# A change to a kernel

A Trainium2 kernel in raw Bass. Each change is traced through the code before it is run; then its result is given, and at the end why.

## The inputs

From the reference program:

~~~python
D_MODEL = 1024
BATCH = 1
SEQ = 512
DEPTH = 2
N_MIXERS = 2
GRID_W = 64
N_MEM = 256
MEM_HEADS = 4
MEM_DH = 64
MEM_W = MEM_HEADS * MEM_DH
NA_HEADS = 12
NA_DH = 64
NA_W = NA_HEADS * NA_DH
WIN_H_MAX = 8
WIN_W = 16
ML_HEADS = 4
ML_DH = 192
ML_W = ML_HEADS * ML_DH
CONV_K = 5
CHUNK = 128
MIX_W = NA_W + MEM_W
N_EXPERTS = 16
N_GROUPS = 4
EXPERTS_PER_GROUP = N_EXPERTS // N_GROUPS
TOP_K = 2
D_EXPERT = 512
MOE_BLOCK = 128
ALPHA = (2 * DEPTH) ** 0.25
BETA = (8 * DEPTH) ** -0.25
LN_EPS = 1e-5
DEPTH_2 = 1
MLA_HEADS = 8
MLA_Q_RANK = 384
MLA_KV_RANK = 256
MLA_NOPE_DIM = 128
MLA_ROPE_DIM = 64
MLA_V_DIM = D_MODEL // MLA_HEADS
ROPE_THETA = 10000.0
Q_BLOCK = 128
DIL_GROUPS = ((128, 1), (512, 4), (2048, 16))
DIL_HEADS = 8
DIL_HEAD_DIM = D_MODEL // DIL_HEADS
N_DIL_HEADS = len(DIL_GROUPS) * DIL_HEADS
REL_BUCKETS = 32
REL_MAX_DIST = 1024
EC_CAPACITY_FACTOR = 2
D_FF_EXPERT = 2 * D_MODEL
N_BRANCHES = 2
NORM_EPS = 1e-6
NEG_INF = -1e30
D_IN = sum(SPLIT_SIZES)
def setup_inputs(seed=0):
    out = dict(first_inputs(seed))
    for name, value in second_inputs(seed + 1).items():
        if name != "x":
            out[name + "_2"] = value
    return out
def setup_inputs(seed=0):
    import zlib
    import numpy as np
    out = dict(_drawn_inputs(seed))
    spreads = {}
    factors = {'mem_ln_g': 5.458,
     'mem_ln_b': 3.253,
     'na_rpb': 5.494,
     'ml_norm_g': 2.85,
     'ml_skip': 4.491,
     'b_ada_2': 4.335,
     'g_norm_mix_2': 8.0,
     'g_q_lat_2': 8.0,
     'g_kv_lat_2': 8.0,
     'w_uq_2': 3.076,
     'rel_bias_2': 3.039,
     'g_norm_ffn_2': 7.894,
     'g_final_2': 2.785}
    for name, (base, spread) in spreads.items():
        noise = np.random.default_rng([zlib.crc32(name.encode()), seed]).standard_normal(out[name].shape)
        drawn = base * np.exp(spread * noise) if base else spread * noise
        out[name] = jnp.asarray(drawn.astype(out[name].dtype))
    for name, factor in factors.items():
        out[name] = (out[name] * factor).astype(out[name].dtype)
    return out
~~~

## The kernel

This version passes the check below. Parts that the changes do not touch are left out, as marked.

~~~python
import math
from contextlib import ExitStack, contextmanager
import numpy as np
import concourse.bass as bass
from concourse import mybir
F32 = mybir.dt.float32
I32 = mybir.dt.int32
U32 = mybir.dt.uint32
ALU = mybir.AluOpType
ACT = mybir.ActivationFunctionType
AX = mybir.AxisListType
ds = bass.ds
P = 128
S = 512
NT = S // P
D = 1024
KD = D // P
# ... lines 18 to 22 left out
GRID_W = 64
# ... lines 24 to 28 left out
WIN_W = 16
# ... lines 30 to 37 left out
MOE_ROWS, MOE_BLOCKS = 96, 26
# ... lines 39 to 44 left out
CAP = 2 * S // N_EXP
# ... lines 46 to 53 left out
    def sem(self, name):
        s = self.nc.alloc_semaphore(f"{self.name}_{name}")
        self.sems.append(s)
        return s
@contextmanager
def stage(nc, name):
    st = Stage(nc, name)
# ... lines 61 to 64 left out
def ring_loop(eng, n, body, unroll=2):
    whole = n // unroll
# ... lines 67 to 69 left out
    elif whole > 1:
        with eng.Fori(0, whole) as i:
# ... lines 72 to 77 left out
def job(W, col0, n_chunks, cw, xT, kp, n_tok, dest, mode, M=P, tok=None, sb=None, add=None, func=ACT.Copy, scale=1.0):
# ... lines 79 to 88 left out
def turn_job(rows, cuts, ident, ready):
    return dict(mode="turn", n=1, G=len(cuts), rows=rows, cuts=cuts, ident=ident, ready=ready, sb=True, add=None, w=None)
# ... lines 91 to 103 left out
def gemms(nc, name, jobs, side=None, order=None, slots=2, after=None, ahead=None, held=None, begun=0):
# ... lines 105 to 110 left out
    with stage(nc, name) as st:
# ... lines 112 to 118 left out
        stored = [st.sem(f"stored{r}") for r in range(2)]
        extra = side(st, evicted, first_tile) if side else None
        last = after(st) if after else None
# ... lines 122 to 126 left out
        with nc.Block() as block:
            @block.sync
            def _(sp):
# ... lines 130 to 140 left out
                if ahead:
# ... lines 142 to 144 left out
                    for r in range(2):
                        sp.wait_ge(stored[r], 16 * len(kept[r::2]))
                    ahead[1](sp)
            @block.tensor
            def _(pe):
                for n, (jb, j) in enumerate(chunks):
# ... lines 151 to 156 left out
                    for g in range(jb["G"]):
# ... lines 158 to 161 left out
                        if jb["mode"] == "turn":
                            lo, wd, dst, scale = jb["cuts"][g]
                            for u in range(NT):
                                mm = nc.tensor.transpose(bank[0:wd, u * P:(u + 1) * P], jb["rows"][:, u, lo:lo + wd],
# ... lines 166 to 186 left out
            def _(act):
                for n, (jb, j) in enumerate(chunks):
                    if jb["sb"] is None:
                        m = saved.index(n)
                        if m >= 2:
                            act.wait_ge(stored[m % 2], 16 * (m // 2))
                    if extra:
                        extra.scalar(act, n)
                    for g in range(jb["G"]):
                        t = first_tile[n] + g
                        act.wait_ge(bank_ready, t + 1)
                        if jb["mode"] == "turn":
                            lo, wd, dst, scale = jb["cuts"][g]
# ... lines 200 to 213 left out
            def _(pool):
                for n, (jb, j) in enumerate(chunks):
# ... lines 216 to 218 left out
                    if jb["sb"] is None:
# ... lines 220 to 229 left out
                        pool.dma_start(out, src).then_inc(stored[m % 2], 16)
                    if extra:
                        extra.pool(pool, n)
                    if last and n == last["chunk"]:
                        for r in range(2):
                            if m >= r:
                                pool.wait_ge(stored[r], 16 * len(range(r, m + 1, 2)))
                        last["issue"](pool)
                for r in range(2):
                    if len(saved) > r:
                        pool.wait_ge(stored[r], 16 * len(range(r, len(saved), 2)))
# ... lines 241 to 246 left out
def prologue(nc, a, x, xT, memT, condT, ident, strict, ones, iota, pidx, weights):
    MT = N_MEM // P
    with stage(nc, "pro") as st:
        it, pi = st.sb("it", [P, P], I32), st.sb("pi", [P, 1], I32)
        m = st.sb("mem", [P, MT, D])
        rows, gb, sg = st.sb("rows", [2 * KD, P]), st.sb("gb", [P, 2 * KD]), st.sb("sg", [P, KD])
# ... lines 253 to 260 left out
        with nc.Block() as block:
            @block.sync
            def _(sp):
# ... lines 264 to 268 left out
                sp.dma_start(rows[0:KD, :], a["mem_ln_g"].rearrange("(k p) -> k p", p=P)).then_inc(gb_in, 16)
                sp.dma_start(rows[KD:2 * KD, :], a["mem_ln_b"].rearrange("(k p) -> k p", p=P)).then_inc(gb_in, 16)
# ... lines 271 to 278 left out
            def _(pe):
# ... lines 280 to 289 left out
                nc.tensor.transpose(mp[0][:, 0:2 * KD], rows[:], ident[0:2 * KD, 0:2 * KD]).then_inc(gb_turned, 1)
# ... lines 291 to 343 left out
def pair_attention(nc, name, ident, jobs, clear=None):
# ... lines 345 to 351 left out
    with stage(nc, name) as st:
# ... lines 353 to 367 left out
        with nc.Block() as block:
            @block.sync
            def _(sp):
                for m, (n, jb, p) in enumerate(loads):
# ... lines 372 to 376 left out
                    if m >= NB - 1:
                        e = len(loads) - NB + 1
                        for rows in zero_rows[len(zero_rows) * (m - NB + 1) // e:len(zero_rows) * (m - NB + 2) // e]:
                            sp.dma_start(rows, z[:]).then_inc(cleared, 16)
# ... lines 381 to 505 left out
def closing(nc, name, x, xT, ident, norms, W=None, moe=None, alpha=1.0, gate=None, h=None, router=None, fetch=None):
# ... lines 507 to 512 left out
    with stage(nc, name) as st:
# ... lines 514 to 519 left out
        part = [st.sb(f"part{r}", [P, 512]) for r in range(2)] if gate is not None else None
        rows = [[st.sb(f"row{n}{t}", [P, D]) for t in range(NT)] for n in range(2)] if moe else None
# ... lines 522 to 536 left out
        last = len(norms) - 1
# ... lines 538 to 542 left out
        with nc.Block() as block:
# ... lines 544 to 604 left out
            def _(dve):
                V = nc.vector
                def resid(t):
                    if moe:
                        dve.wait_ge(got[t], 32)
                        dve.wait_ge(scaled, t + 1)
                        V.scalar_tensor_tensor(rows[0][t][:], rows[1][t][:], moe["wB"][:, t:t + 1], rows[0][t][:], ALU.mult, ALU.add)
                        V.drain()
                        V.scalar_tensor_tensor(x[:, t, :], x[:, t, :], alpha, rows[0][t][:], ALU.mult, ALU.add)
                    for q in range(2):
                        cut = slice(q * 512, (q + 1) * 512)
                        if W is not None:
# ... lines 617 to 620 left out
                            else:
                                if t == 0 and q == 0:
                                    dve.wait_ge(vec_in, 16 * n_vec)
                                V.tensor_mul(part[q][:], o_ps[t % 2][q][:], gt[:, cut]).then_inc(bank_taken, 1)
                                V.drain()
                                V.tensor_add(x[:, t, cut], x[:, t, cut], part[q][:])
# ... lines 627 to 681 left out
            def _(act):
                def weigh(t):
                    if moe:
                        act.wait_ge(got[t], 32)
                        nc.scalar.activation(rows[0][t][:], rows[0][t][:], ACT.Copy, scale=moe["wA"][:, t:t + 1]).then_inc(scaled, 1)
# ... lines 687 to 718 left out
            def _(pool):
                if moe:
                    pool.wait_ge(idx_ready, 1)
                    for t in range(NT):
                        for n in range(2):
                            pool.indirect_dma_start(out=rows[n][t][:], out_offset=None, in_=moe["y"],
# ... lines 725 to 757 left out
        acc, thr, over = st.sb("acc", [P, NT + 1, E]), st.sb("thr", [P, Q]), st.sb("over", [P, E, Q])
# ... lines 759 to 852 left out
                V.drain()
                V.tensor_tensor_scan(ends[:], nb[:], ones[:, 0:E], 0.0, ALU.add, ALU.add)
                V.drain()
                V.scalar_tensor_tensor(starts[:], ends[:], 1.0, nb[:], ALU.subtract, ALU.subtract)
                V.drain()
                V.scalar_tensor_tensor(pos[:], starts[:].unsqueeze(1).to_broadcast([P, NT, E]), float(MOE_ROWS),
                                       cm[:, 0:NT * E].rearrange("p (t e) -> p t e", e=E), ALU.mult, ALU.add)
                V.drain()
                V.tensor_mul(tmp[:], oh[0][:], pos[:])
                V.tensor_mul(eq[:], oh[1][:], pos[:])
                V.drain()
                V.tensor_reduce(posA[:], tmp[:], AX.X, ALU.add)
                V.tensor_reduce(posB[:], eq[:], AX.X, ALU.add)
                V.drain()
                V.tensor_copy(idx[0][:], posA[:])
                V.tensor_copy(idx[1][:], posB[:])
                wide = [P, NT, MOE_ROWS]
                row_no = iota[:, 0:MOE_ROWS].unsqueeze(1).to_broadcast(wide)
                V.tensor_tensor(oneh[:], row_no, posA[:].unsqueeze(2).to_broadcast(wide), ALU.is_equal)
                V.tensor_tensor(at_b[:], row_no, posB[:].unsqueeze(2).to_broadcast(wide), ALU.is_equal)
                V.drain()
                V.tensor_add(oneh[:], oneh[:], at_b[:])
                V.tensor_tensor(below[:], iota[:, 0:B].unsqueeze(2).to_broadcast([P, B, E]),
                                ends[:].unsqueeze(1).to_broadcast([P, B, E]), ALU.is_ge)
                V.drain()
                V.tensor_reduce(bl[:], below[:], AX.X, ALU.add)
                V.drain()
                V.tensor_scalar(blk_e[:, 0:B], bl[:], float(E - 1), None, ALU.min)
                V.drain()
                V.tensor_scalar(bl[:, 0:B // 2], iota[:, 0:B // 2], 2.0, ends[:, E - 1:E], ALU.mult, ALU.is_lt)
                V.drain()
                V.tensor_reduce(nbl[:], bl[:, 0:B // 2], AX.X, ALU.add)
                V.drain()
                V.tensor_scalar(blk_e[:, B:B + 1], nbl[:], 1.0, None, ALU.subtract)
def moe_load(sp, w, w_ready, weights, n, e):
    sp.dma_start(w[n][:], weights[n][ds(e, 1)].rearrange("a (k p) n -> p (a k) n", p=P)).then_inc(w_ready[n], 16)
def moe_experts(nc, name, x, ident, sbr, idx, oneh, slots_dram, weights, y_dram, w, w_ready):
    blk_e = sbr[4]
    KF = D_EXP // P
    MB, MAIN, TAIL = MOE_ROWS, 64, 32
    lo, hi = slice(0, MAIN), slice(MAIN, P)
    last = MOE_BLOCKS // 2 - 1
    with stage(nc, name) as st:
        xs = [st.sb(f"xs{r}", [MB, D]) for r in range(2)]
        xs_ready = [st.sem(f"xs_ready{r}") for r in range(2)]
        xg = [st.sb(f"xg{r}", [P, KD, MB]) for r in range(2)]
        sig, up, hid = ([st.sb(f"{n}{r}", [MAIN, D_EXP]) for r in range(2)] for n in ("sig", "up", "hid"))
        tsig, tup, thid = ([st.sb(f"{n}{r}", [MAIN, D_EXP // 2]) for r in range(2)] for n in ("tsig", "tup", "thid"))
        hT = [st.sb(f"hT{r}", [P, KF, MB]) for r in range(2)]
        yb = [st.sb(f"y{r}", [P, 512]) for r in range(2)]
        ytb = [st.sb(f"yt{r}", [P, 256]) for r in range(2)]
        x_ps, h_ps = st.ps("x_ps"), st.ps("h_ps")
        gu_ps = [st.ps(f"gu_ps{r}") for r in range(2)]
        tgu_ps = [st.ps(f"tgu_ps{r}", (P, 256)) for r in range(2)]
        y_ps, ty_ps = st.ps("y_ps"), st.ps("ty_ps", (P, 256))
        turned, xg_copied = st.sem("turned"), st.sem("xg_copied")
        main_ready, tail_ready = st.sem("main_ready"), st.sem("tail_ready")
        act_main, act_tail = st.sem("act_main"), st.sem("act_tail")
# ... lines 911 to 917 stand in the diff
            @block.sync
            def _(sp):
                def rows(b, r):
                    sp.dma_start(xs[r][:], slots_dram[ds(b * MB, MB), :]).then_inc(xs_ready[r], 16)
                def load_pair(i):
                    e = [sp.value_load(blk_e[0:1, ds(2 * i + 2 + r, 1)], min_val=0, max_val=N_EXP - 1) for r in range(2)]
                    for r in range(2):
                        sp.wait_ge(turned, 4 * i + 2 * r + 3)
                        rows(2 * i + 2 + r, r)
                        sp.wait_ge(tail_ready, 2 * i + r + 3)
                        moe_load(sp, w[r], w_ready[r], weights, 0, e[r])
                        moe_load(sp, w[r], w_ready[r], weights, 1, e[r])
                    for r in range(2):
                        sp.wait_ge(down_ready, 2 * i + r + 3)
                        moe_load(sp, w[r], w_ready[r], weights, 2, e[r])
                n1 = pairs_less_one(sp)
                second = sp.value_load(blk_e[0:1, 1:2], min_val=0, max_val=N_EXP - 1)
# ... lines 935 to 943 stand in the diff
                    bank = (x_ps, h_ps)[h]
                    for c in range(4):
                        for t in range(NT):
                            mm = nc.tensor.matmul(bank[:, c * MB:(c + 1) * MB], x[:, t, (4 * h + c) * P:(4 * h + c + 1) * P],
                                                  oneh[:, t, :], start=(t == 0), stop=(t == NT - 1))
                    mm.then_inc(turned, 1)
                def turn_x(b, r, i, h):
                    if h == 0:
                        pe.wait_ge(xs_ready[r], 16 * i + 16)
                    pe.wait_ge(xg_copied, 2 * b + h + 1)
                    for c in range(4):
                        mm = nc.tensor.transpose(x_ps[:, c * MB:(c + 1) * MB], xs[r][:, (4 * h + c) * P:(4 * h + c + 1) * P],
                                                 ident[0:MB, 0:MB])
                    mm.then_inc(turned, 1)
                def gate_up(i, r):
                    b = 2 * i + r
                    pe.wait_ge(xg_copied, 2 * b + 3)
                    for n in range(2):
                        pe.wait_ge(w_ready[r][n], 16 * i + 16)
                    pe.wait_ge(hid_main, b + 1)
                    for k in range(KD):
                        for n, part in enumerate((lo, hi)):
                            mm = nc.tensor.matmul(gu_ps[r][part, :], xg[r][:, k, 0:MAIN],
                                                  w[r][n][:, k * D_EXP:(k + 1) * D_EXP], start=(k == 0), stop=(k == KD - 1))
                    mm.then_inc(main_ready, 1)
                def gate_up_tail(i, r):
                    b = 2 * i + r
                    pe.wait_ge(hid_tail, b + 1)
                    for k in range(KD):
                        for q in range(4):
                            n, c0 = q // 2, k * D_EXP + q % 2 * 256
                            mm = nc.tensor.matmul(tgu_ps[r][q * TAIL:(q + 1) * TAIL, :], xg[r][:, k, MAIN:MB],
                                                  w[r][n][:, c0:c0 + 256], start=(k == 0), stop=(k == KD - 1))
                    mm.then_inc(tail_ready, 1)
                def turn_h(i, r):
                    b = 2 * i + r
                    pe.wait_ge(hid_main, b + 3)
                    pe.wait_ge(hT_ready, b + 1)
                    for f in range(KF):
                        nc.tensor.matmul(h_ps[:, f * MAIN:(f + 1) * MAIN], hid[r][:, f * P:(f + 1) * P],
                                         ident[0:MAIN, 0:MAIN], start=True, stop=True)
                    pe.wait_ge(hid_tail, b + 3)
                    for c in range(2):
                        c0 = (KF + c) * MAIN
                        mm = nc.tensor.matmul(h_ps[:, c0:c0 + MAIN], thid[r][:, c * P:(c + 1) * P], ident[0:MAIN, 0:MAIN],
                                              start=True, stop=True)
                    mm.then_inc(hT_ps_ready, 1)
                def down(i, r):
                    b = 2 * i + r
                    pe.wait_ge(hT_ready, b + 2)
                    pe.wait_ge(w_ready[r][2], 16 * i + 16)
                    pe.wait_ge(y_copied, b + 1)
                    for f in range(KF):
                        for h, part in enumerate((lo, hi)):
                            c0 = f * D + h * 512
                            nc.tensor.matmul(y_ps[part, :], hT[r][:, f, 0:MAIN], w[r][2][:, c0:c0 + 512],
                                             start=(f == 0), stop=(f == KF - 1))
                    for f in range(KF):
                        for q in range(4):
                            c0 = f * D + q * 256
                            mm = nc.tensor.matmul(ty_ps[q * TAIL:(q + 1) * TAIL, :], hT[r][:, f, MAIN:MB],
                                                  w[r][2][:, c0:c0 + 256], start=(f == 0), stop=(f == KF - 1))
                    mm.then_inc(down_ready, 1)
                def body(i, more):
                    gate_up(i, 0)
                    turn_x(2 * i + 1, 1, i, 0)
                    gate_up_tail(i, 0)
                    turn_x(2 * i + 1, 1, i, 1)
                    gate_up(i, 1)
                    gate_up_tail(i, 1)
                    turn_h(i, 0)
                    if more:
                        turn_x(2 * i + 2, 0, i, 0)
                    down(i, 0)
                    if more:
                        turn_x(2 * i + 2, 0, i, 1)
                    turn_h(i, 1)
                    down(i, 1)
                n1 = pairs_less_one(pe)
                first_x(0)
                first_x(1)
                with pe.Fori(0, n1) as i:
                    body(i, True)
                body(n1, False)
            @block.vector
            def _(dve):
                V = nc.vector
                dve.sem_inc(hid_main, 2)
                dve.sem_inc(hid_tail, 2)
                dve.sem_inc(hT_ready, 1)
                n1 = pairs_less_one(dve)
                def hidden(i, r):
                    b = 2 * i + r
                    dve.wait_ge(act_main, b + 1)
                    V.tensor_mul(sig[r][:], sig[r][:], gu_ps[r][lo, :])
                    V.drain()
                    V.tensor_mul(hid[r][:], sig[r][:], up[r][:]).then_inc(hid_main, 1)
                    dve.wait_ge(act_tail, b + 1)
                    V.tensor_mul(tsig[r][:], tsig[r][:], tgu_ps[r][lo, :])
                    V.drain()
                    V.tensor_mul(thid[r][:], tsig[r][:], tup[r][:]).then_inc(hid_tail, 1)
                def turn(i, r):
                    dve.wait_ge(hT_ps_ready, 2 * i + r + 1)
                    V.tensor_copy(hT[r][:, :, 0:MAIN], h_ps[:, 0:KF * MAIN].rearrange("p (f s) -> p f s", s=MAIN))
                    V.tensor_copy(hT[r][:, :, MAIN:MB].rearrange("p (h c) s -> p h c s", c=2),
                                  h_ps[:, KF * MAIN:(KF + 2) * MAIN].rearrange("p (c h s) -> p h c s", c=2, h=2))
                    V.drain().then_inc(hT_ready, 1)
                def body(i):
                    hidden(i, 0)
                    hidden(i, 1)
                    turn(i, 0)
                    turn(i, 1)
                with dve.Fori(0, n1) as i:
                    body(i)
                body(n1)
            @block.scalar
            def _(act):
                act.sem_inc(xg_copied, 1)
                act.sem_inc(turned, 1)
# ... lines 1063 to 1070 stand in the diff
                    nc.scalar.activation(xg[r][:, 4 * h:4 * h + 4, :].rearrange("p c s -> p (c s)"), bank[:, 0:4 * MB],
                                         ACT.Copy).then_inc(xg_copied, 1)
                def main(i, r):
                    act.wait_ge(main_ready, 2 * i + r + 1)
                    nc.scalar.activation(sig[r][:], gu_ps[r][lo, :], ACT.Sigmoid)
                    nc.scalar.activation(up[r][:], gu_ps[r][hi, :], ACT.Copy).then_inc(act_main, 1)
                def tail(i, r):
                    act.wait_ge(tail_ready, 2 * i + r + 3)
                    nc.scalar.activation(tsig[r][:], tgu_ps[r][lo, :], ACT.Sigmoid)
# ... lines 1080 to 1094 stand in the diff
                    tail(i, 0)
                    copy_x(2 * i + 1, 1, 1)
                    main(i, 1)
                    tail(i, 1)
                    if more:
                        copy_x(2 * i + 2, 0, 0)
                    rows_out(i, 0)
                    if more:
                        copy_x(2 * i + 2, 0, 1)
# ... lines 1104 to 1115 stand in the diff
                    for n in range(2):
# ... lines 1117 to 1122 stand in the diff
    with nc.sbuf_tensor(f"escore{i}", [P, NT, N_EXP], F32) as escore:
        closing(nc, f"mix{i}", x, xT, ident, [ln(a["ln_g"][i, 0], a["ln_b"][i, 0])], W=a["w_out"][i], alpha=ALPHA,
                router=(a["router_w"], escore, ACT.Exp, -1.0))
        with ExitStack() as c:
            w = [[c.enter_context(nc.sbuf_tensor(f"moe{i}_w{n}{r}", [P, KD * D_EXP], F32)) for n in range(3)] for r in range(2)]
            w_ready = [[nc.alloc_semaphore(f"moe{i}_w_ready{n}{r}") for n in range(3)] for r in range(2)]
            idx = [c.enter_context(nc.sbuf_tensor(f"moe{i}_idx{n}", [P, NT], U32)) for n in range(2)]
            oneh = c.enter_context(nc.sbuf_tensor(f"moe{i}_oneh", [P, NT, MOE_ROWS], F32))
            route(nc, f"route{i}", escore, a["router_b"], sbr, idx, oneh, strict, ones, iota, weights, w[0], w_ready[0])
            moe_experts(nc, f"moe{i}", x, ident, sbr, idx, oneh, slots, weights, y_dram, w, w_ready)
            nc.clear_and_free_semaphores(w_ready[0] + w_ready[1])
            nc.all_engine_barrier()
    closing(nc, f"exp{i}", x, xT, ident, norms, alpha=ALPHA, h=h,
            moe=dict(posA=sbr[0], posB=sbr[1], wA=sbr[2], wB=sbr[3], y=y_dram))
def memory_pairs(memq, mk, mv, xT):
    return pjob(MEM_HEADS // 2, lambda p, u: memq[:, p, u * P:(u + 1) * P], lambda p, u, part: mk[part, p, :],
                lambda h, u, c: mv[:, c, h * MEM_DH:(h + 1) * MEM_DH],
                lambda p, hf, o: (xT[:, NA_W // P + p, hf * 256:(hf + 1) * 256], o), MEM_DH ** -0.5)
def build(nc, a, out):
    def dram(name, shape, dt=F32):
        return nc.dram_tensor(name, list(shape), dt, kind="Internal").ap()
    with ExitStack() as ctx:
        def sb(name, shape, dt=F32):
            return ctx.enter_context(nc.sbuf_tensor(name, list(shape), dt))
        x, xT = sb("x", [P, NT, D]), sb("xT", [P, KD, S])
        ident, strict, ones, iota = (sb(n, [P, P]) for n in ("ident", "strict", "ones", "iota"))
        pidx = sb("pidx", [P, 1])
        sbr = [sb(n, [P, NT]) for n in ("posA", "posB", "wA", "wB")] + [sb("blk_e", [P, MOE_BLOCKS + 1], I32)]
        cst = (ident, strict, ones, iota, pidx)
        held = ctx.enter_context(ExitStack())
        mk, mv, memq = (held.enter_context(nc.sbuf_tensor(n, [P, 2, w], F32))
                        for n, w in (("mk", N_MEM), ("mv", MEM_W), ("memq", S)))
        mod = dram("mod", [1, 6 * D])
        biases = [dram("bias0", [DIL_H * 4 * UNIT0])] + [dram(f"bias{g}", [DIL_H, P, 4 * P]) for g in (1, 2)]
        nav = dram("nav", [S, NA_W])
        win = a["na_w_in"][0]
        slots = y_dram = dram("slots", [SLOT_ROWS, D])
        start = [min(max(b * WIN_W - WIN_W // 2, 0), GRID_W - SPAN) for b in range(N_CB)]
        with ExitStack() as c0:
            naq, nak = (c0.enter_context(nc.sbuf_tensor(n, [P, NA_W // P, S], F32)) for n in ("naq", "nak"))
            v_na = c0.enter_context(nc.sbuf_tensor("v_na", [P, 2 * N_CB, NA_W], F32))
            with nc.sbuf_tensor("memT", [P, KD, N_MEM], F32) as memT, nc.sbuf_tensor("condT", [P, KD, 1], F32) as condT, \
                    ExitStack() as cw:
                by_cb = lambda bank, row: (bank.rearrange("p (r b c) -> p b r c", r=ROWS, c=WIN_W),
                                           row.rearrange("p (b r c) -> p b r c", b=N_CB, c=WIN_W))
                v_job = job(win, 2 * NA_W, 2, 384, xT, P, S, nav, "N")
                k_job = job(win, NA_W, 2, 384, xT, P, S, None, "T", sb=lambda j, g: nak[:, 3 * j + g, :])
                q_job = job(win, 0, 2, 384, xT, P, S, None, "T", tok=by_cb, sb=lambda j, g: naq[:, 3 * j + g, :])
                mq_job = job(win, 3 * NA_W, 1, MEM_W, xT, P, S, None, "T", sb=lambda j, g: memq[:, g, :])
                mk_job = job(a["w_mem_kv"], 0, 1, MEM_W, memT, P, N_MEM, None, "T", sb=lambda j, g: mk[:, g, :])
                mv_job = job(a["w_mem_kv"], MEM_W, 1, MEM_W, memT, P, N_MEM, None, "N", sb=lambda j, g: mv[:, g, :])
                ada_job = job(a["w_ada_2"][0], 0, 16, 384, condT, P, 1, mod, "row", add=a["b_ada_2"])
                ada_job["one"] = ones[0:1, 0:1]
                big = [(v_job, 0), (v_job, 1), (k_job, 0), (k_job, 1), (q_job, 0), (q_job, 1), (mq_job, 0)]
                small = [(ada_job, j) for j in range(16)]
                seq = [(mk_job, 0), (mv_job, 0)]
                for n, c in enumerate(big):
# ... lines 1180 to 1199 left out
            na = pjob(NA_HEADS // 2, lambda p, u: naq[:, p, u * P:(u + 1) * P],
                      lambda p, u, part: nak[part, p, :].rearrange("p (r c) -> p r c", c=GRID_W)[:, :, start[u]:start[u] + SPAN],
# ... lines 1202 to 1206 left out
        moe_layer(nc, 0, a, x, xT, cst, slots, y_dram, sbr, [ln(a["ln_g"][0, 1], a["ln_b"][0, 1])])
        mlstm_mixer(nc, a, x, xT, cst, mk, mv, memq)
        held.close()
        second_block(nc, a, x, xT, cst, mod, biases, out, dram, slots, y_dram, sbr)
# ... lines 1211 to 1220 left out
def mlstm_inputs(nc, a, xT, ident, ones, pidx, memq, xc, zs, q, k, v, a_tok, e_tok, negm, sel, mask):
# ... lines 1222 to 1234 left out
    with stage(nc, "ml1") as st:
# ... lines 1236 to 1251 left out
        with nc.Block() as block:
# ... lines 1253 to 1284 left out
            def _(pe):
# ... lines 1286 to 1318 left out
                for h in range(NH):
                    for t in range(NT):
                        bank = begin(n)
                        parts = head_pieces(h)
                        for i, (c, rows) in enumerate(parts):
                            mm = nc.tensor.matmul(bank[:, 0:ML_DH], xm[rows, c, pad + t * P:pad + (t + 1) * P],
                                                  wq[rows, 2 * NCH + c, :], start=(i == 0), stop=(i == len(parts) - 1))
                        mm.then_inc(ready, 1)
                        n += 1
                for h in range(NH):
                    pe.wait_ge(xc_ready, 1 if h < 2 else 2)
                    for s in range(2):
                        for g in range(HC):
                            bank = begin(n)
                            parts = head_pieces(h)
                            for i, (c, rows) in enumerate(parts):
                                mm = nc.tensor.matmul(bank[0:96, :], wq[rows, s * NCH + c, g * 96:(g + 1) * 96],
                                                      xc[rows, c, :], start=(i == 0), stop=(i == len(parts) - 1))
# ... lines 1337 to 1428 left out
def mlstm_scan(nc, q, k, v, a_tok, e_tok, negm, sel, mask, hs):
# ... lines 1430 to 1432 left out
    units = [(n, d, h, s, lo, hi) for n, (d, h) in enumerate(combos) for (s, lo, hi) in tiles[d]]
    with stage(nc, "scan") as st:
# ... lines 1435 to 1445 left out
        with nc.Block() as block:
            @block.tensor
            def _(pe):
# ... lines 1449 to 1453 left out
                def scores(m):
                    n, d, h, s, lo, hi = units[m]
                    if m >= 2:
                        pe.wait_ge(wt_ready, m - 1)
                    for c in range(HC):
                        mm = nc.tensor.matmul(s_ps[m % 2][:, 0:(hi - lo) * P], k[:, h * HC + c, s * P:(s + 1) * P],
                                              q[:, h * HC + c, lo * P:hi * P], start=(c == 0), stop=(c == HC - 1))
# ... lines 1461 to 1463 left out
                for m, (n, d, h, s, lo, hi) in enumerate(units):
# ... lines 1465 to 1471 left out
                    for t in range(lo, hi):
                        first = t % 2 == 0 and s == (0 if d == 0 else t)
                        last = t % 2 == 1 and s == (t if d == 0 else NT - 1)
                        mm = nc.tensor.matmul(num_at(n, t), wt[m % 2][:, (t - lo) * P:(t - lo + 1) * P], v[:, s, h, :],
# ... lines 1476 to 1478 left out
            def _(act):
                for m, (n, d, h, s, lo, hi) in enumerate(units):
# ... lines 1481 to 1485 left out
                    bias, x0 = a_tok[:, c0:c0 + 1], (s - lo) * P
                    last = nc.scalar.activation(dec[m % 3][:, x0:x0 + P], diag[n % 2][:, s, :], ACT.Exp, bias=bias)
                    if d == 0 and s < NT - 1:
                        last = nc.scalar.activation(dec[m % 3][:, P:(hi - lo) * P], b_ps[n % 2][:, (s + 1) * P:S], ACT.Exp, bias=bias)
# ... lines 1490 to 1493 left out
            def _(dve):
# ... lines 1495 to 1524 left out
                for m, (n, d, h, s, lo, hi) in enumerate(units):
# ... lines 1526 to 1529 left out
                    V.tensor_mul(wt[m % 2][:, 0:(hi - lo) * P], s_ps[m % 2][:, 0:(hi - lo) * P],
                                 dec[m % 3][:, 0:(hi - lo) * P]).then_inc(wt_ready, 1)
# ... lines 1532 to 1624 left out
class RelativeBias:
    def __init__(self, nc, a, biases, groups, st, kept=None, space=None):
# ... lines 1627 to 1641 left out
        self.neg_ready, self.ready, self.stored = st.sem("neg_ready"), st.sem("bias_ready"), st.sem("bias_stored")
# ... lines 1643 to 1659 left out
    def store(self, q, g):
        acc = self.acc[g]
        if g == 0:
            units = self.biases[0].rearrange("(h u p n) -> u p h n", h=DIL_H, u=4, p=P)
            for u in range(4):
                at = u * P - 64 - G0_START[u] + 64
                q.dma_start(units[u][:, :, at:at + BAND], acc[:, :, u * BAND:(u + 1) * BAND]).then_inc(self.stored, 16)
        else:
            blocks = self.biases[2].rearrange("h (c p) (u d i) -> c d p h u i", c=4, u=4, d=4)
            for c in range(4):
                for u in range(4):
                    q.dma_start(blocks[c, c][:, :, u, :], acc[32 * c:32 * c + 32, :, u * 32:(u + 1) * 32]) \
                        .then_inc(self.stored, 16)
        return (4, 0, 16)[g]
    def finish(self, q):
        self.issue(q)
        q.wait_ge(self.stored, 16 * self.sent)
    def issue(self, q):
# ... lines 1678 to 1681 left out
        for n, g in enumerate(self.groups):
            if g not in self.kept:
                q.wait_ge(self.ready, n + 1)
                self.sent += self.store(q, g)
# ... lines 1686 to 1692 left out
    def vector(self, dve):
# ... lines 1694 to 1700 left out
        for g in self.groups:
# ... lines 1702 to 1719 left out
            with dve.Fori(0, N_REL // 2) as i:
                for r in range(2):
                    V.tensor_copy(self.row[r][:], self.tab[:, ds((2 * i + r) * DIL_H + g * N_REL * DIL_H, DIL_H)])
# ... lines 1723 to 1730 left out
class LatentSide:
    def __init__(self, nc, a, st, evicted, first_tile, bias, at, rows, pe, kp, gq, gk, qpe, kpe):
        self.nc, self.a, self.bias, self.evicted, self.first_tile, self.at = nc, a, bias, evicted, first_tile, at
        self.rows, self.pe, self.kp, self.gq, self.gk, self.qpe, self.kpe = rows, pe, kp, gq, gk, qpe, kpe
# ... lines 1735 to 1737 left out
        cut = lambda buf, c: buf[:, c * S:(c + 1) * S]
# ... lines 1739 to 1753 left out
    def before_ahead(self, sp):
        sp.wait_ge(self.bias.stored, 16 * 4)
# ... lines 1756 to 1765 left out
    def pool(self, pool, n):
        if n == self.at["bias"]:
            self.bias.issue(pool)
        if n == self.at["store"]:
# ... lines 1770 to 1775 left out
    def vector(self, dve):
        V, x, mv, sq, rs = self.nc.vector, self.rows, self.mv, self.sq, self.rs
# ... lines 1778 to 1780 left out
        for t in range(NT):
            for n, (lo, hi) in enumerate(rng):
                V.bn_stats(self.stats[:, t, n, :], x[:, t, lo:hi])
# ... lines 1784 to 1794 left out
        for t in range(NT):
            for n, (lo, hi) in enumerate(rng):
                last = V.tensor_scalar(x[:, t, lo:hi], x[:, t, lo:hi], rs[:, t * 2 + n:t * 2 + n + 1], None, ALU.mult)
# ... lines 1798 to 1800 left out
    def rope(self, dve):
# ... lines 1802 to 1813 left out
        for part in (TWO_PI_1, TWO_PI_2, TWO_PI_3):
            V.drain()
            V.scalar_tensor_tensor(ang, kk, -part, ang, ALU.mult, ALU.add)
# ... lines 1817 to 1850 left out
class BandBuffers:
    R, RB = 6, 4
# ... lines 1853 to 1869 left out
    def rest(self):
        self.ga = self.sb("bias", [P, self.RB, 4 * 256])
        self.bias = [self.ga[:, r, :] for r in range(self.RB)]
        self.more = self.sb("more", [P, 4, D])
        self.v0 = [self.x_T[:, n, :] for n in range(4)] + [self.more[:, n, :] for n in range(len(self.starts) - 4)]
# ... lines 1875 to 1903 left out
def second_attention(nc, ident, bb, xT, h, ogs, sts, gates):
    R, RB, U, H = bb.R, bb.RB, 4, DIL_H
# ... lines 1906 to 1919 left out
    with stage(nc, "att") as st:
# ... lines 1921 to 1940 left out
        y_pool, y_dve, y_turned, y_copied = st.sem("y_pool"), st.sem("y_dve"), st.sem("y_turned"), st.sem("y_copied")
# ... lines 1942 to 1948 left out
        with nc.Block() as block:
            @block.sync
            def _(sp):
# ... lines 1952 to 1960 left out
                for n in range(3 * H + 2):
# ... lines 1962 to 1982 left out
                    if n == 3 * H - 1:
                        sp.wait_ge(pv_done, M0)
                        for t in range(NT):
                            sp.dma_start(bb.more[:, t, :], gates[t * P:(t + 1) * P, D:2 * D]).then_inc(gb_in, 16)
# ... lines 1987 to 1990 left out
            def _(pool):
                def store(g, half, n):
                    pool.wait_ge(out_done, last_of[n] + 1)
                    cut = slice(half * 4 * P, (half + 1) * 4 * P)
                    for u in range(U):
                        to = dilated_views(g)[1](ogs[g], u)
                        pool.dma_start(to[:, :, cut] if g == 2 else to[:, cut], og[g][:, u, cut]).then_inc(og_stored[g], 16)
                for i, g in enumerate(ORDER[0:2]):
                    store(g, 0, i * H + 3)
                    store(g, 1, i * H + 7)
# ... lines 2001 to 2006 left out
                def gate(b):
# ... lines 2008 to 2012 left out
                    return nc.gpsimd.tensor_tensor(h[:, t, cut], h[:, t, cut], bb.more[:, t, cut], ALU.mult)
# ... lines 2014 to 2031 left out
            def _(pe):
# ... lines 2033 to 2086 left out
                def final(f):
# ... lines 2088 to 2091 left out
                    if f:
                        pe.wait_ge(y_copied, f)
# ... lines 2094 to 2210 left out
            def _(act):
# ... lines 2212 to 2234 left out
                def final(f):
                    act.wait_ge(y_turned, f + 1)
                    nc.scalar.activation(xT[:, f, :], y_ps[:], ACT.Copy).then_inc(y_copied, 1)
# ... lines 2238 to 2254 left out
def ec_route(nc, a, elog, ident, aff, rank, gt2, gf, more):
    E = N_EXP
    with stage(nc, "ecr") as st:
# ... lines 2258 to 2267 left out
        with nc.Block() as block:
            @block.sync
            def _(sp):
                sp.dma_start(gt2[0][:], bcast_rows(gt2[1])).then_inc(vec_in, 16)
                sp.dma_start(gf[0][:], bcast_rows(gf[1])).then_inc(vec_in, 16)
                more(sp)
# ... lines 2274 to 2325 left out
def ec_load(sp, a, ring, ring_in, e, s, r):
    if s < KD:
        for m, src in enumerate((a["w_gate_2"][0], a["w_up_2"][0])):
            rows = src[ds(e, 1)].rearrange("a (k p) n -> p (a k) n", p=P)
            sp.dma_start(ring[r][:, m * D_FF:(m + 1) * D_FF], rows[:, s, :]).then_inc(ring_in[r], 16)
    else:
        d = s - KD
        rows = a["w_down_2"][0][ds(e, 1)].rearrange("a (d p j) n -> p (a d) j n", d=4, p=P)
        for m in range(2):
            sp.dma_start(ring[r][:, m * D_FF:(m + 1) * D_FF].rearrange("p (j n) -> p j n", n=D),
                         rows[:, d, 2 * m:2 * m + 2, :]).then_inc(ring_in[r], 16)
def ec_experts(nc, a, x, h, xT, ident, iota, aff, rank, gt2, gf, out_dram, ring, ring_in):
# ... lines 2338 to 2340 left out
    lo, hi = slice(0, CAP), slice(CAP, P)
    units = [(t, hh) for t in range(NT) for hh in range(2)]
    hid, up = (xT[lo, 4 * r:4 * r + 4, :].rearrange("p k s -> p (k s)") for r in range(2))
    with stage(nc, "ec") as st:
# ... lines 2345 to 2358 left out
        down_ready, y_copied = st.sem("down_ready"), st.sem("y_copied")
        comb_ready, comb_copied = st.sem("comb_ready"), st.sem("comb_copied")
        part_ready, added = st.sem("part_ready"), st.sem("added")
        d_ready, sq_ready, root_ready, out_ready, stored = (st.sem(n) for n in ("d_ready", "sq_ready", "root_ready",
                                                                                "out_ready", "stored"))
# ... lines 2364 to 2367 left out
        with nc.Block() as block:
            @block.sync
            def _(sp):
# ... lines 2371 to 2384 left out
                for t in range(NT):
                    sp.wait_ge(out_ready, t + 1)
                    sp.dma_start(out_dram[t * P:(t + 1) * P, :], x[:, t, :]).then_inc(stored, 16)
                sp.wait_ge(stored, 16 * NT)
            @block.tensor
            def _(pe):
# ... lines 2391 to 2408 left out
                def part(i, n, bank, own=False):
                    t, hh = units[n]
                    if n == 0:
                        pe.wait_ge(comb_copied, i + 1)
                        pe.wait_ge(y_copied, 2 * i + 1)
# ... lines 2414 to 2417 left out
                def gate_up(i, ex):
# ... lines 2419 to 2421 left out
                    for k in range(KD):
# ... lines 2423 to 2425 left out
                        for n in range(NS):
                            if k == 0:
                                pe.wait_ge(gu_free, 8 * i + 4 * ex + n + 1)
                            for m, half in enumerate((lo, hi)):
# ... lines 2430 to 2436 left out
                        if ex == 0:
                            part(i, k, x_ps)
# ... lines 2439 to 2446 left out
                def down(i, ex, d):
# ... lines 2448 to 2451 left out
                    if d == 0:
                        pe.wait_ge(y_copied, 2 * i + ex + 1)
                    for j in range(4):
                        for hh, half in enumerate((lo, hi)):
# ... lines 2456 to 2462 left out
                with pe.Fori(0, PAIRS) as i:
# ... lines 2464 to 2482 left out
                for n in range(8):
                    part(PAIRS, n, tail_ps[n], own=True)
            @block.vector
            def _(dve):
                V = nc.vector
                dve.sem_inc(gu_free, 4)
                dve.sem_inc(hT_ready, 2)
# ... lines 2490 to 2494 left out
                dve.sem_inc(y_copied, 1)
                def ranks(v):
                    V.tensor_copy(pr[:], rank[:, :, ds(2 * v, 2)])
# ... lines 2498 to 2517 left out
                with dve.Fori(0, PAIRS) as i:
                    for ex in range(2):
# ... lines 2520 to 2522 left out
                        for n in range(NS):
                            dve.wait_ge(act_ready, 8 * i + 4 * ex + n + 1)
                            V.tensor_mul(hid[:, n_of(n)], hid[:, n_of(n)], gu_ps[n][lo, :]).then_inc(gu_free, 1)
# ... lines 2526 to 2530 left out
                        if ex == 0:
                            V.tensor_copy(ga[:], aff[:, :, ds(2 * i, 2)])
# ... lines 2533 to 2539 left out
                        for hh, half in enumerate((lo, hi)):
                            e = V.tensor_mul(y[lo if ex == 0 else hi, n_of(hh)], y_ps[half, :], gt2[half, n_of(hh)])
                        e.then_inc(y_copied, 1)
# ... lines 2543 to 2562 left out
            def _(act):
                act.sem_inc(xg_copied, 1)
                act.sem_inc(comb_copied, 1)
# ... lines 2566 to 2571 left out
                with act.Fori(0, PAIRS) as i:
                    for ex in range(2):
                        for n in range(NS):
                            act.wait_ge(gu_ready, 8 * i + 4 * ex + n + 1)
                            nc.scalar.activation(hid[:, n_of(n)], gu_ps[n][lo, :], ACT.Sigmoid)
                            nc.scalar.activation(up[:, n_of(n)], gu_ps[n][hi, :], ACT.Copy).then_inc(act_ready, 1)
# ... lines 2578 to 2594 left out
def second_block(nc, a, x, xT, cst, mod, biases, out, dram, slots, y_dram, sbr):
# ... lines 2596 to 2598 left out
    with nc.sbuf_tensor("h", [P, NT, D], F32) as h, ExitStack() as held:
        moe_layer(nc, 1, a, x, xT, cst, slots, y_dram, sbr,
# ... lines 2601 to 2612 left out
        rows = hf[:, 0:NT * n_lat].rearrange("p (t f) -> p t f", t=NT)
        pe = hf[:, 0:4 * S].rearrange("p (c s) -> p c s", s=S)
        kp = hf[:, 6 * S:8 * S].rearrange("p (c s) -> p c s", s=S)
        with ExitStack() as c1:
            bb = BandBuffers(nc, c1, qks, vs, biases, xT, h, (q_all, k_all, v_all, qpe, kpe))
            with ExitStack() as c2:
# ... lines 2619 to 2623 left out
                lat_job = job(win, 0, 2, n_lat // 2, xT, P, S, None, "N",
                              sb=lambda j, g: rows[:, g, j * (n_lat // 2):(j + 1) * (n_lat // 2)])
# ... lines 2626 to 2629 left out
                turned = turn_job(rows, cuts, ident, lambda side: side.x_ready)
# ... lines 2631 to 2637 left out
                marks = dict(bias=begin[id(gate_job)] + 3, sqrt=begin[id(qk_jobs[1])] + 1, pe=begin[id(ups[1])], sin=begin[id(v_jobs[0])] + 1,
                             store=begin[id(qk_jobs[0])] + 1)
                gemms(nc, "proj2", jobs, ahead=(begin[id(gate_job)] - 1, bb.first),
                      side=lambda st, evicted, first: LatentSide(nc, a, st, evicted, first,
                                                                 RelativeBias(nc, a, biases, (0, 1), st, {1: bb.acc1}, {0: bb.acc0}),
                                                                 marks, rows, pe, kp, gq, gk, qpe, kpe))
# ... lines 2644 to 2649 left out
        ring = [sb(f"ring{r}", [P, 2 * D_FF]) for r in range(EC_AHEAD)]
# ... lines 2651 to 2659 left out
        def more(sp):
            for s in range(EC_AHEAD, N_RING):
                ec_load(sp, a, ring, ring_in, 0, s, s)
        ec_route(nc, a, elog, ident, aff, rank, (gate, gt2), (gain, a["g_final_2"]), more)
# ... lines 2664 to 2666 left out
def na_bias_layout(rpb):
# ... lines 2668 to 2670 left out
    lo = np.clip(q_cols - WIN_W // 2, 0, GRID_W - WIN_W)[:, :, None]
    kc = key_cols[:, None, :]
    inside = (kc >= lo) & (kc < lo + WIN_W)
# ... lines 2674 to 2729 left out
~~~

## The check

Each version is built for the chip and then run in the instruction-level simulator with its race detector on. The run must end, and the outputs must be finite and agree with the reference within bounds. A version can fail by a data race, a semaphore race, a deadlock, NaN or inf, wrong values, a read of memory that it has not written, or a refusal by the build. The simulator fills memory that was never written with NaN and refuses most reads of bytes that still belong to an earlier tile. The race detector takes semaphore waits and drains, with what follows from them, as order. Queue order serves between TensorE's matmuls and transposes, except in the row-tile case below; on another engine it does not order a compute instruction's write after an earlier compute instruction's read, whatever the distance. It also counts as data races, when nothing orders them, two engines on one PSUM bank and 32-partition quadrant, reads included; two matmuls from different row tiles of one tiling mode into one bank and quadrant; and two Pool instructions in which different Q7 cores both read or both write the same 16 partitions, the cores being counted from each operand's start partition. A wait on an engine's compute instruction covers its earlier compute instructions. Most reads of SBUF or PSUM bytes last written under another tensor's name are refused, padding included.

## Change 1, to the kernel above

~~~diff
--- before.py
+++ after.py
@@ -911,7 +911,7 @@
         hid_main, hid_tail = st.sem("hid_main"), st.sem("hid_tail")
         hT_ps_ready, hT_ready = st.sem("hT_ps_ready"), st.sem("hT_ready")
         down_ready, y_copied = st.sem("down_ready"), st.sem("y_copied")
-        stored, put = [st.sem(f"stored{r}") for r in range(2)], st.sem("put")
+        stored, yb_free, last_out, put = st.sem("stored"), st.sem("yb_free"), st.sem("last_out"), st.sem("put")
         def pairs_less_one(eng):
             return eng.value_load(blk_e[0:1, MOE_BLOCKS:MOE_BLOCKS + 1], min_val=N_EXP // 2 - 1, max_val=last)
         with nc.Block() as block:
@@ -935,9 +935,17 @@
                 for n in range(3):
                     moe_load(sp, w[1], w_ready[1], weights, n, second)
                 sp.wait_ge(put, 16 * 2 * NT)
-                rows(1, 1)
                 with sp.Fori(0, n1) as i:
                     load_pair(i)
+                for r in range(2):
+                    b = 2 * n1 + r
+                    sp.wait_ge(y_copied, b + 2)
+                    for h, part in enumerate((lo, hi)):
+                        sp.dma_start(y_dram[ds(b * MB, MAIN), h * 512:(h + 1) * 512], yb[r][part, :]).then_inc(last_out, 16)
+                    for q in range(4):
+                        sp.dma_start(y_dram[ds(b * MB + MAIN, TAIL), q * 256:(q + 1) * 256],
+                                     ytb[r][q * TAIL:(q + 1) * TAIL, :]).then_inc(last_out, 16)
+                sp.wait_ge(last_out, 16 * 12)
             @block.tensor
             def _(pe):
                 def first_x(h):
@@ -1063,8 +1071,7 @@
                 act.sem_inc(tail_ready, 2)
                 act.sem_inc(down_ready, 2)
                 act.sem_inc(y_copied, 1)
-                for r in range(2):
-                    act.sem_inc(stored[r], 32)
+                act.sem_inc(yb_free, 2)
                 n1 = pairs_less_one(act)
                 def copy_x(b, r, h, bank=x_ps):
                     act.wait_ge(turned, 2 * b + h + 2)
@@ -1080,15 +1087,11 @@
                     nc.scalar.activation(tup[r][:], tgu_ps[r][hi, :], ACT.Copy).then_inc(act_tail, 1)
                 def rows_out(i, r):
                     b = 2 * i + r
-                    act.wait_ge(stored[r], 32 * i + 32)
+                    act.wait_ge(yb_free, b + 1)
                     act.wait_ge(down_ready, b + 3)
                     nc.scalar.activation(ytb[r][:], ty_ps[:], ACT.Copy)
                     nc.scalar.activation(yb[r][:], y_ps[:], ACT.Copy)
                     nc.scalar.drain().then_inc(y_copied, 1)
-                    act.wait_ge(y_copied, b + 2)
-                    act.dma_start(y_dram[ds(b * MB, MAIN), :].rearrange("s (h n) -> h s n", h=2), yb[r][:]).then_inc(stored[r], 16)
-                    act.dma_start(y_dram[ds(b * MB + MAIN, TAIL), :].rearrange("s (q n) -> q s n", q=4), ytb[r][:]) \
-                        .then_inc(stored[r], 16)
                 def body(i, more):
                     main(i, 0)
                     copy_x(2 * i + 1, 1, 0)
@@ -1104,12 +1107,11 @@
                     rows_out(i, 1)
                 copy_x(0, 0, 0)
                 copy_x(0, 0, 1, h_ps)
+                act.wait_ge(put, 16 * 2 * NT)
+                act.dma_start(xs[1][:], slots_dram[MB:2 * MB, :]).then_inc(xs_ready[1], 16)
                 with act.Fori(0, n1) as i:
                     body(i, True)
                 body(n1, False)
-                for r in range(2):
-                    act.wait_ge(stored[r], 32 * n1 + 64)
-                    act.sem_inc(y_copied, 1)
             @block.gpsimd
             def _(pool):
                 for t in range(NT):
@@ -1117,6 +1119,20 @@
                         pool.indirect_dma_start(out=slots_dram, in_=x[:, t, :], in_offset=None,
                                                 out_offset=bass.IndirectOffsetOnAxis(ap=idx[n][:, t:t + 1], axis=0)) \
                             .then_inc(put, 16)
+                n1 = pairs_less_one(pool)
+                def store(i, r):
+                    b = 2 * i + r
+                    pool.wait_ge(y_copied, b + 2)
+                    for h, part in enumerate((lo, hi)):
+                        pool.dma_start(y_dram[ds(b * MB, MAIN), h * 512:(h + 1) * 512], yb[r][part, :]).then_inc(stored, 16)
+                    for q in range(4):
+                        pool.dma_start(y_dram[ds(b * MB + MAIN, TAIL), q * 256:(q + 1) * 256],
+                                       ytb[r][q * TAIL:(q + 1) * TAIL, :]).then_inc(stored, 16)
+                    pool.wait_ge(stored, 96 * b + 96)
+                    pool.sem_inc(yb_free, 1)
+                with pool.Fori(0, n1) as i:
+                    for r in range(2):
+                        store(i, r)
 def moe_layer(nc, i, a, x, xT, cst, slots, y_dram, sbr, norms, h=None):
     ident, strict, ones, iota, pidx = cst
     weights = [a[n][i] for n in ("exp_w_gate", "exp_w_up", "exp_w_down")]
~~~

### Trace

1. The diff, hunk by hunk.
 - Semaphores: `stored[0..1]` becomes one `stored`; `yb_free` and `last_out` are new; `put` stays.
 - sync: `rows(1, 1)` goes; after the loop, six stores per r from `yb[r]`/`ytb[r]` to `y_dram`, on `last_out`, then a wait for 192.
 - scalar start: `stored[r]` +32 becomes `yb_free` +2.
 - `rows_out`: waits on `yb_free`; its self-wait on `y_copied` and both stores go.
 - scalar before the loop: waits on `put`, loads `xs[1]` from rows 96:192 of `slots_dram`. Its final waits and increments go.
 - gpsimd: loads n1, then loops over `store(i, r)` with six DMAs, a wait on `stored`, and `yb_free` +1.

2. Semaphore counts on `stored`. Each `store` issues 2 + 4 DMAs, so 96. The wait is `96 * b + 96`: b=0 gives 96, b=1 gives 192, and with n1=12 the last is b=23, 2304. Could a later DMA fill in for an unfinished one? No: each group is fully awaited before the next is issued, and the threshold equals the total of everything issued. `last_out`: 2 blocks × 6 × 16 = 192 = `16 * 12`. All are required, so an intermediate value is never used.

3. `yb_free`. The scalar engine adds 2, and pool adds 1 per stored block. `act.wait_ge(yb_free, b + 1)`: b=0 needs 1 and b=1 needs 2, both given by the scalar queue's own earlier increment. b=2 needs 3, so store(b=0) must have finished, and it read `yb[0]`, the buffer b=2 rewrites. In general b+1 = 2 + (b-1), so stores 0..b-2 are done. At n1=7: b=14 needs 15 (13 stores, 0..12) and b=15 needs 16 (14 stores, 0..13); pool makes exactly 14. Can different increments meet a wait ambiguously? Pool's increments come in one order, each after a completed wait, and the initial 2 precede every pool increment through `y_copied`. Each threshold identifies one prefix of pool's stores.

4. `y_copied`. It starts at 1 and gains 1 per `rows_out` through `nc.scalar.drain().then_inc(y_copied, 1)`, so block b finishes at b+2. Pool waits b+2; sync waits `b + 2` with b = 2·n1 + r. The drain comes after both activations, so `yb[r]` and `ytb[r]` are complete when the DMA reads them. pe's `down` waits b+1, the previous block's count, before overwriting `y_ps` and `ty_ps`. The removed final increments had no printed waiter.

5. The removed self-wait `act.wait_ge(y_copied, b + 2)` also ordered the scalar engine's later work after its earlier work. Is any later scalar write now unordered?
 - `sig`/`up`: rewritten after `main_ready`, which pe raises after `hid_main` b+1, that is, after the vector engine consumed block b-2, itself after `act_main`.
 - `tsig`/`tup`: the same through `hid_tail` and `tail_ready`.
 - `xg[r]`: rewritten after `turned`, whose transposes follow the matmuls that read it in TensorE order.
 - `yb`/`ytb`: step 3.
 - The scalar engine writes no PSUM here, so its PSUM reads meet only pe writes, guarded by `xg_copied`, `hid_main`, `hid_tail` and `y_copied`. Each survives.

6. The moved load of `xs[1]`. Does it read rows before the scatters land? `act.wait_ge(put, 16 * 2 * NT)` is 128, and NT × 2 = 8 scatters give 8 × 16 = 128. The Trainium skill's DMA page says data has landed only at the full increment; the full total is awaited. Shapes: `xs[1]` is [96, 1024] and rows 96:192 by 1024 match. The first `turn_x(1, 1, 0, h)` waits `xs_ready[1]` ≥ 16, given by this DMA.

7. `xs_ready[1]` now gets increments from two queues. Could sync's DMA satisfy pe's first wait? sync's `rows(3, 1)` follows `turned` ≥ 4·0 + 2 + 3 = 5. `turned` is 1 (initial) + 2 (`first_x`) + 2 (both halves of `turn_x(1)`), so 5 comes only after pe passed its wait for 16. The same count orders the write of `xs[1]` after its reads. `xs[0]`'s first load needs `turned` ≥ 3, and nothing earlier reads it. sync keeps its own `put` wait before the loop, so rows 192 onward are scattered before they are read.

8. `slots` and `y_dram` are one DRAM tensor. Does pool's store of block 0 race with the scatters into rows 0:96? The chain is put=128 → scalar load → `xs_ready[1]` → `turn_x(1)` → `down(0)` later in pe's body → `down_ready` → `rows_out` → `y_copied` ≥ 2 → pool. Ordered. Block 1's store writes rows 96:192 after `xs[1]`'s load was consumed, by the same chain. A middle block, i=3, r=0, b=6: rows 576:672 were loaded by `rows(6, 0)` at load_pair(2), and pe waited on it in `turn_x(6, ...)` before `down(3, 0)`. Other blocks' loads touch other rows.

9. Addressing. Before: "s (h n) -> h s n" with h=2 placed partitions 0:64 in columns 0:512 and 64:128 in 512:1024. Now `lo` with h=0 and `hi` with h=1, each [64, 512], give the same. The tail: q·32 partitions to q·256 columns, [32, 256], rows b·96+64 to b·96+96, the same map. The two h stores name disjoint bytes. The largest b is 25, with rows ending at 2496 = 26 × 96, the same reach the removed stores had. Every source starts at 0, 32, 64 or 96 in one partition dimension, and fp32 moves without a cast, legal from SP or Pool.

10. Deadlock. Scalar's `put` wait follows `copy_x(0,0,0)` and `(0,0,1)`, which need only `first_x`; pool's scatters depend on nothing in this block. pool stores b after `y_copied`; scalar asks for the store of b-2 only, so no cycle. sync's last `load_pair(n1-1)` needs `down_ready` 2·n1 + 2 = 2 + 2·n1 downs, all from looped bodies, before its final stores. Scalar's final pair waits on pool, never on sync's final stores. The last weights are loaded before sync reaches those stores.

11. End of stage. pool's last store is awaited by `stored`, the final pair by `last_out`, so the next `closing` gathers from landed data, given the stage's end (lines left out). Pool's `value_load` reads `blk_e`, written in `route`; whether the stage border there is a barrier is in left-out lines that the other engines' loads rest on too. Semaphores: four where three were; no SBUF or PSUM is added.

12. Weighing. The riskiest new access is the `xs[1]` load on the scalar queue, sharing `xs_ready[1]` with sync and `slots` with pool's scatters. `act.wait_ge(put, 16 * 2 * NT)` closes the data side and `sp.wait_ge(turned, 4 * i + 2 * r + 3)` the semaphore side. Buffer reuse closes on `yb_free` ≥ b+1. No fault was found; the forecast is that the version passes.

Verdict before the run: it passes the check (chance of passing: 90 in 100).

### Result

The version passed the check. It also gave the right result on a Trainium2 chip.

## Why change 1 passed

A near version failed with a data race:

~~~text
RaceCondition: Single-core race (core 0)
READ(slots) without proper synchronization with prior op WRITE(slots) that updates moe0_put to 16, but this READ only waited on moe0_put >= 0 since its last clear or decrement (5 increments before that are not counted). Both are SDMA packets (numbered per (queue, engine) ring, over the whole run, in the order their producers registered them): prior is packet #34 on SWDGE queue 0 (qPoolDynamic) engine 0; current is packets on HWDGE queue of SP (qSPDynamicHW) engines 0,1,2,3,4,5,6,7,8,9,10,11,12,13,14,15 (#110 on engine 0): different DMA queues, and nothing but a waited semaphore orders packets  [cut]
[cut]
~~~

From that version to this one (the hunks that bear on the fault; 3 others are left out):

~~~diff
--- before.py
+++ after.py
@@ -938,6 +935,16 @@
                 for n in range(3):
                     moe_load(sp, w[1], w_ready[1], weights, n, second)
+                sp.wait_ge(put, 16 * 2 * NT)
                 with sp.Fori(0, n1) as i:
                     load_pair(i)
+                for r in range(2):
+                    b = 2 * n1 + r
+                    sp.wait_ge(y_copied, b + 2)
+                    for h, part in enumerate((lo, hi)):
+                        sp.dma_start(y_dram[ds(b * MB, MAIN), h * 512:(h + 1) * 512], yb[r][part, :]).then_inc(last_out, 16)
+                    for q in range(4):
+                        sp.dma_start(y_dram[ds(b * MB + MAIN, TAIL), q * 256:(q + 1) * 256],
+                                     ytb[r][q * TAIL:(q + 1) * TAIL, :]).then_inc(last_out, 16)
+                sp.wait_ge(last_out, 16 * 12)
             @block.tensor
             def _(pe):
@@ -1104,17 +1105,12 @@
                     if more:
                         copy_x(2 * i + 2, 0, 1)
-                    else:
-                        store(i, 0)
                     rows_out(i, 1)
-                    if not more:
-                        store(i, 1)
                 copy_x(0, 0, 0)
                 copy_x(0, 0, 1, h_ps)
+                act.wait_ge(put, 16 * 2 * NT)
+                act.dma_start(xs[1][:], slots_dram[MB:2 * MB, :]).then_inc(xs_ready[1], 16)
                 with act.Fori(0, n1) as i:
                     body(i, True)
                 body(n1, False)
-                for r in range(2):
-                    act.wait_ge(stored[r], 32 * n1 + 64)
-                    act.sem_inc(y_copied, 1)
             @block.gpsimd
             def _(pool):
@@ -1125,12 +1121,17 @@
                             .then_inc(put, 16)
                 n1 = pairs_less_one(pool)
-                pool.wait_ge(put, 16 * 2 * NT)
-                pool.dma_start(xs[1][:], slots_dram[MB:2 * MB, :]).then_inc(xs_ready[1], 16)
+                def store(i, r):
+                    b = 2 * i + r
+                    pool.wait_ge(y_copied, b + 2)
+                    for h, part in enumerate((lo, hi)):
+                        pool.dma_start(y_dram[ds(b * MB, MAIN), h * 512:(h + 1) * 512], yb[r][part, :]).then_inc(stored, 16)
+                    for q in range(4):
+                        pool.dma_start(y_dram[ds(b * MB + MAIN, TAIL), q * 256:(q + 1) * 256],
+                                       ytb[r][q * TAIL:(q + 1) * TAIL, :]).then_inc(stored, 16)
+                    pool.wait_ge(stored, 96 * b + 96)
+                    pool.sem_inc(yb_free, 1)
                 with pool.Fori(0, n1) as i:
                     for r in range(2):
-                        pool.wait_ge(y_copied, 2 * i + r + 2)
-                        main_rows, tail_rows = y_rows(2 * i + r)
-                        pool.dma_start(main_rows, yb[r][:]).then_inc(stored[r], 16)
-                        pool.dma_start(tail_rows, ytb[r][:]).then_inc(stored[r], 16)
+                        store(i, r)
 def moe_layer(nc, i, a, x, xT, cst, slots, y_dram, sbr, norms, h=None):
     ident, strict, ones, iota, pidx = cst
~~~

The easiest place to break was the first slot load inside sync's loop. `load_pair(0)` issues `rows(2, 0)` after `sp.wait_ge(turned, 4 * i + 2 * r + 3)`, here 3. `act.sem_inc(turned, 1)` and the two `first_x` calls supply that 3 without any scattered data. Only `sp.wait_ge(put, 16 * 2 * NT)`, 128 for eight scatters, orders this read after pool's indirect writes. Change 1 removes `rows(1, 1)` beneath that wait and keeps the wait.

The near version loaded `xs[1]` on pool behind `pool.wait_ge(put, 16 * 2 * NT)` and had no such wait on sync. Its message matches: `READ(slots)` on `qSPDynamicHW`, a prior `WRITE(slots)` on `qPoolDynamic`, and "only waited on moe0_put >= 0". The likely read is `rows(2, 0)`. The next load, `rows(3, 1)`, needs `turned` at 5, which comes after pe waits on `xs_ready[1]` and so follows the scatters. The rule comes from the message: nothing but a waited semaphore orders packets on different DMA queues. The Trainium skill's DMA page likewise asks for a wait on the full completion count.

The load moved to the scalar queue has its own `act.wait_ge(put, 16 * 2 * NT)`. Reuse of `yb` and `ytb` is held by `act.wait_ge(yb_free, b + 1)`.

The trace in hindsight. The forecast was right. Steps 6 and 7 decided it: 128 on `put` before the `xs[1]` load, and "sync keeps its own `put` wait before the loop". Step 12 ranked the scalar load as riskiest, while the near run broke at sync's loop read, which step 7 had closed.

Step 5 is false in "its PSUM reads meet only pe writes". The vector engine also reads `gu_ps[r][lo, :]`, `tgu_ps[r][lo, :]` and `h_ps`. The `gu_ps` and `tgu_ps` reads follow `act_main` and `act_tail`, and scalar's next reads follow `hid_main` and `hid_tail` through pe. The `h_ps` copy precedes through `xg_copied`.

Step 11 rested on left-out lines for the stage's end and for the visibility of `blk_e`. The pass settles both for the simulator, and the separate chip run gave the right result.

To carry over. When a DMA load moves to another queue, check that each queue still reading the scattered buffer keeps its own path to the scatters' full count, beginning with the first looped load, whose other wait may be met by increments that follow no scatter.
